# A change to a kernel

A Trainium2 kernel in Tile for eight cores. Each change is traced through the code before it is run; then its result is given, and at the end why.

## The inputs

From the reference program:

~~~python
D_MODEL = 1024
BATCH = 1
SEQ = 512
DEPTH = 1
N_MEM = 256
MEM_HEADS = 4
MEM_HEAD_DIM = 128
MEM_WIDTH = MEM_HEADS * MEM_HEAD_DIM
D_RNN = 3 * D_MODEL // 4
LRU_BLOCK = 64
N_LRU_BLOCKS = D_RNN // LRU_BLOCK
CONV_WIDTH = 4
LRU_C = 8.0
DIL_GROUPS = ((128, 1), (512, 4), (2048, 16))
N_DIL_GROUPS = len(DIL_GROUPS)
HEADS_PER_GROUP = 4
DIL_HEAD_DIM = 64
N_DIL_HEADS = N_DIL_GROUPS * HEADS_PER_GROUP
DIL_QKV_WIDTH = 3 * N_DIL_HEADS * DIL_HEAD_DIM
DIL_OUT_WIDTH = HEADS_PER_GROUP * DIL_HEAD_DIM
NUM_BUCKETS = 32
MAX_DISTANCE = 2048
N_BRANCHES = 3
D_FF = 4 * D_MODEL
EPS = 1e-6
NEG = -1e30
SPLITS = (D_RNN, 2 * D_RNN, 2 * D_RNN + DIL_QKV_WIDTH, 2 * D_RNN + DIL_QKV_WIDTH + MEM_WIDTH)
D_IN = 2 * D_RNN + DIL_QKV_WIDTH + MEM_WIDTH + N_BRANCHES * D_MODEL
kernel_name = "hybrid_rglru_dilated_attn_memxattn_block"
_drawn_inputs = setup_float32
def setup_float32(seed: int = 0) -> dict:
    key = jax.random.key(0)
    ks = jax.random.split(key, 24)
    f32 = jnp.float32
    def nrm(k, shape, fan_in):
        return jax.random.normal(k, shape, f32) * (fan_in ** -0.5)
    def gain(k, n):
        return 1.0 + 0.05 * jax.random.normal(k, (n,), f32)
    u = jax.random.uniform(ks[11], (D_RNN,), f32, 0.9, 0.999)
    sig = u ** (1.0 / LRU_C)
    lam = jnp.log(sig) - jnp.log1p(-sig)
    return {
        "x": jax.random.normal(ks[0], (BATCH, SEQ, D_MODEL), f32),
        "mem": jax.random.normal(ks[1], (BATCH, N_MEM, D_MODEL), f32),
        "g_mix": gain(ks[2], D_MODEL),
        "w_in": nrm(ks[3], (D_MODEL, D_IN), D_MODEL),
        "b_gate": 0.01 * jax.random.normal(ks[4], (N_BRANCHES * D_MODEL,), f32),
        "conv_w": nrm(ks[5], (CONV_WIDTH, D_RNN), CONV_WIDTH),
        "conv_b": 0.01 * jax.random.normal(ks[6], (D_RNN,), f32),
        "w_rg_a": nrm(ks[7], (N_LRU_BLOCKS, LRU_BLOCK, LRU_BLOCK), LRU_BLOCK),
        "b_rg_a": 0.01 * jax.random.normal(ks[8], (D_RNN,), f32),
        "w_rg_x": nrm(ks[9], (N_LRU_BLOCKS, LRU_BLOCK, LRU_BLOCK), LRU_BLOCK),
        "b_rg_x": 0.01 * jax.random.normal(ks[10], (D_RNN,), f32),
        "lru_lambda": lam,
        "w_lru_out": nrm(ks[12], (D_RNN, D_MODEL), D_RNN),
        "rel_bias": 0.1 * jax.random.normal(ks[13], (NUM_BUCKETS, N_DIL_HEADS), f32),
        "w_dil_out": nrm(ks[14], (DIL_OUT_WIDTH, D_MODEL), DIL_OUT_WIDTH),
        "g_mem": gain(ks[15], D_MODEL),
        "w_mem_kv": nrm(ks[16], (D_MODEL, 2 * MEM_WIDTH), D_MODEL),
        "w_mem_out": nrm(ks[17], (MEM_WIDTH, D_MODEL), MEM_WIDTH),
        "w_out": nrm(ks[18], (D_MODEL, D_MODEL), D_MODEL),
        "g_mlp": gain(ks[19], D_MODEL),
        "w_mlp_in": nrm(ks[20], (D_MODEL, D_FF), D_MODEL),
        "w_mlp_out": nrm(ks[21], (D_FF, D_MODEL), D_FF),
        "g_final": gain(ks[22], D_MODEL),
    }
def setup_float32(seed=0):
    import zlib
    import numpy as np
    out = dict(_drawn_inputs(seed))
    spreads = {}
    factors = {'g_mix': 2.949,
     'b_gate': 23.781,
     'conv_b': 3.254,
     'b_rg_a': 64.0,
     'b_rg_x': 57.903,
     'rel_bias': 6.605,
     'g_mem': 8.0,
     'g_mlp': 4.768}
    for name, (base, spread) in spreads.items():
        noise = np.random.default_rng([zlib.crc32(name.encode()), seed]).standard_normal(out[name].shape)
        drawn = base * np.exp(spread * noise) if base else spread * noise
        out[name] = __import__('jax').numpy.asarray(drawn.astype(out[name].dtype))
    for name, factor in factors.items():
        out[name] = (out[name] * factor).astype(out[name].dtype)
    return out
def setup_inputs():
    return {k: jnp.asarray(v).astype(jnp.bfloat16) for k, v in setup_float32(0).items()}
~~~

## The kernel

This version passes the check below.

~~~python
import math
import numpy as np
from contextlib import ExitStack
from concourse import mybir
import concourse.bass as bass
AF = mybir.ActivationFunctionType
ALU = mybir.AluOpType
AX = mybir.AxisListType
BF = mybir.dt.bfloat16
F32 = mybir.dt.float32
EPS = 1e-6
NEG = -1e30
def input_shard_spec():
    c8 = ("core_a", "core_b", "hbm")
    return {
        "w_lru_out": (None, c8),
        "w_dil_out": (None, c8),
        "w_mem_out": (None, c8),
        "w_out": (None, c8),
        "w_mlp_in": (None, c8),
        "w_mlp_out": (c8, None),
    }
def _bucket(d):
    d = np.asarray(d)
    df = np.maximum(d, 1).astype(np.float32)
    large = 16 + (np.log(df / np.float32(16)) / np.float32(math.log(128.0)) * np.float32(16)).astype(np.int32)
    large = np.minimum(large, 31)
    return np.where(d < 16, d, large)
def _strips():
    n = np.arange(256)
    m = 127 - n
    oh = np.zeros((33, 9 * 256), np.float32)
    for idx in range(9):
        if idx < 7:
            off = 4 * m + (3 - idx)
            ok = (off >= 0) & (off <= 128)
            b = _bucket(np.maximum(off, 0))
        else:
            ok = m >= 0
            if idx == 8:
                ok = ok & (m % 4 == 0)
            b = _bucket(np.maximum(m, 0) * 4)
        row = np.where(ok, b, 32)
        oh[row, idx * 256 + n] = 1.0
    return oh
def _bf16(a):
    import ml_dtypes
    return np.ascontiguousarray(a).astype(ml_dtypes.bfloat16)
def kernel(tc, ins, outs):
    nc = tc.nc
    out = outs[0]
    G = [list(range(8))]
    with ExitStack() as es:
        P = es.enter_context(tc.sbuf_pool(name="sb", bufs=1))
        W2 = es.enter_context(tc.sbuf_pool(name="wk", bufs=2))
        PS = es.enter_context(tc.psum_pool(name="ps", bufs=1))
        DR = es.enter_context(tc.tile_pool(name="dr", bufs=1, space=bass.MemoryType.DRAM))
        def T(shape, dt, name, tag=None):
            return P.tile(shape, dt, name=name, tag=tag or name)
        def MM(shape=(128, 512), dt=F32, name="mm"):
            return PS.tile(list(shape), dt, name=name, tag="mm", bufs=4)
        memall = T([128, 8, 256], BF, "memall")
        dilall = T([64, 8, 256], BF, "dilall")
        uall = [T([96, 8, 256], BF, f"uall{i}") for i in range(2)]
        mgall = [T([128, 8, 256], BF, f"mgall{i}") for i in range(2)]
        x2all = [T([128, 8, 256], BF, f"x2all{i}") for i in range(2)]
        rs = [T([128, 1024], BF, f"rs{i}") for i in range(3)]
        rs3 = [T([128, 512], BF, f"rs3{i}") for i in range(2)]
        fin = [T([128, 8, 256], BF, f"fin{i}") for i in range(2)]
        S, A, Q = nc.sync, nc.scalar, nc.gpsimd
        ET = mybir.EngineType
        es.enter_context(tc.manual_schedule(engines={ET.SP, ET.Activation, ET.PE, ET.DVE, ET.Pool}))
        x = ins["x"]
        xs = T([128, 4, 1024], BF, "xs")
        xv = x[0].rearrange("(i r) d -> i r d", r=4)
        tab = T([33, 12], BF, "tab")
        oh_d = nc.inline_tensor(_bf16(_strips()), name="onehot_strips")
        oh = T([33, 9 * 256], BF, "oh")
        V = T([8, 128], BF, "V")
        V2 = T([19, 128], BF, "V2")
        VR = T([8, 768], BF, "VR")
        nc.vector.memset(tab[:], NEG)
        for r in range(4):
            S.dma_start(out=xs[:, r, :], in_=xv[:, r, :])
        A.dma_start(out=tab[0:32, :], in_=ins["rel_bias"][:, :])
        A.dma_start(out=V[:, :], in_=ins["g_mix"].rearrange("(k p) -> k p", p=128))
        A.dma_start(out=VR[0:4, :], in_=ins["conv_w"][:, :])
        ident = T([128, 128], BF, "ident")
        Q.memset(ident[:], 1.0)
        Q.affine_select(ident[:], ident[:], pattern=[[-1, 128]], base=0, channel_multiplier=1,
                        compare_op=ALU.is_equal, fill=0.0)
        for j, nm in enumerate(("conv_b", "b_rg_a", "b_rg_x", "lru_lambda")):
            Q.dma_start(out=VR[4 + j:5 + j, :], in_=ins[nm][:].unsqueeze(0))
        junk = T([128, 512], BF, "junk")
        nc.vector.memset(junk[:], 0.0)
        pid = S.partition_id()
        h, odd, m_ = pid // 2, pid % 2, pid // 2
        pidp = nc.tensor.partition_id()
        hp, halfp = pidp // 2, pidp % 2
        pidv = nc.vector.partition_id()
        halfv, mv_ = pidv % 2, pidv // 2
        pida = A.partition_id()
        pidq = Q.partition_id()
        mq, oddq = pidq // 2, pidq % 2
        def warm(n, rhs, name):
            pw = MM(name="pw" + name)
            w = rhs.shape[-1]
            for _ in range(n):
                nc.tensor.matmul(pw[:, 0:w], lhsT=junk[:, 0:128], rhs=rhs, start=True, stop=True)
        warm(3, junk[:], "0")
        onesf = T([128, 128], F32, "onesf")
        nc.vector.memset(onesf[:], 1.0)
        wrg = []
        for nm in ("w_rg_a", "w_rg_x"):
            t = T([128, 96], BF, nm + "_s")
            nc.vector.memset(t[:], 0.0)
            wrg.append(t)
        xl = T([128, 515], BF, "xl")
        nc.vector.memset(xl[:, 0:3], 0.0)
        mhalf = T([128, 4], F32, "mhalf")
        nc.vector.memset(mhalf[:], -0.5)
        J = T([128, 128], BF, "J")
        Q.memset(J[:], 1.0)
        Q.affine_select(J[:], J[:], pattern=[[1, 128]], base=-127, channel_multiplier=1,
                        compare_op=ALU.is_equal, fill=0.0)
        wf = ins["w_rg_a"].rearrange("n a b -> (n a) b")
        Q.dma_start(out=wrg[0][0:64, 0:64], in_=wf[bass.ds((mq * 3 + oddq * 2) * 64, 64), :])
        Q.dma_start(out=wrg[0][64:96, 64:96], in_=wf[bass.ds((mq * 3 + 1) * 64 + oddq * 32, 32), bass.ds(oddq * 32, 32)])
        Q.dma_start(out=wrg[0][96:128, 64:96], in_=wf[bass.ds((mq * 3 + 1) * 64 + 32 - oddq * 32, 32), bass.ds(oddq * 32, 32)])
        wv_ = ins["w_in"].rearrange("(k p) c -> p k c", p=128)
        fbs = m_ * 192 + odd * 128
        hos = m_ * 192 + 64 + odd * 32
        hxs = m_ * 192 + 96 - odd * 32
        wxl = T([128, 8, 128], BF, "wxl")
        S.dma_start(out=wxl[:, :, 0:64], in_=wv_[:, :, bass.ds(fbs, 64)])
        S.dma_start(out=wxl[:, :, 64:96], in_=wv_[:, :, bass.ds(hos, 32)])
        S.dma_start(out=wxl[:, :, 96:128], in_=wv_[:, :, bass.ds(hxs, 32)])
        S.dma_start(out=oh[:], in_=oh_d[:, :])
        wgl = T([128, 8, 96], BF, "wgl")
        S.dma_start(out=wgl[:, :, 0:64], in_=wv_[:, :, bass.ds(fbs + 768, 64)])
        S.dma_start(out=wgl[:, :, 64:96], in_=wv_[:, :, bass.ds(hos + 768, 32)])
        S.dma_start(out=V2[0:8, :], in_=ins["g_mem"].rearrange("(k p) -> k p", p=128))
        S.dma_start(out=V2[8:16, :], in_=ins["g_mlp"].rearrange("(k p) -> k p", p=128))
        S.dma_start(out=V2[16:19, :], in_=ins["b_gate"].rearrange("(b d) -> b d", b=3)[:, bass.ds(pid * 128, 128)])
        wqk = T([128, 8, 6, 64], BF, "wqk")
        wvv = T([128, 8, 3, 64], BF, "wvv")
        for (i, col) in ((0, 0), (1, 256), (2, 768), (3, 1024), (4, 512), (5, 1280)):
            S.dma_start(out=wqk[:, :, i, :], in_=wv_[:, :, bass.ds(h * 64 + (1536 + col), 64)])
        ms = T([128, 2, 1024], BF, "ms")
        wqm = T([128, 8, 128], BF, "wqm")
        Bt = T([128, 7, 128], BF, "Bt")
        st_sb = T([1, 7 * 256], BF, "st_sb")
        st_d = DR.tile([1, 7 * 256], BF, name="st_d")
        stx = T([128, 2, 6], F32, "stx")
        hT = T([128, 8, 4, 128], BF, "hT")
        hTf = hT[:].rearrange("p k r i -> p k (r i)")
        tpx = [MM((128, 2, 4, 128), BF, f"tpx{j}") for j in range(4)]
        def sumsq(src, col):
            ja = W2.tile([128, 512], BF, name=f"ja{col}", tag="ja")
            jb = W2.tile([128, 512], BF, name=f"jb{col}", tag="jb")
            nc.scalar.activation(ja[:], src[:, 0:512], AF.Square, accum_out=stx[:, 0, col:col + 1])
            nc.vector.scalar_tensor_tensor(jb[:], src[:, 512:1024], 1.0, src[:, 512:1024], op0=ALU.mult,
                                           op1=ALU.mult, accum_out=stx[:, 1, col:col + 1])
        rst = T([128, 6], F32, "rst")
        r32 = T([128, 6], F32, "r32")
        vtt = PS.tile([128, 16], BF, name="vt", tag="sc", bufs=2)
        vt, vt2 = vtt[:, 0:8], vtt[:, 8:16]
        for r in range(4):
            for k in range(8):
                nc.tensor.transpose(tpx[k // 2][:, k % 2, r, :], xs[:, r, k * 128:(k + 1) * 128], ident[:])
            if r == 0:
                nc.tensor.transpose(vt, V[:], ident[0:8, 0:8])
            sumsq(xs[:, r, :], r)
        vec = T([128, 8], F32, "vec")
        nc.vector.tensor_copy(vec[:], vt)
        nc.vector.scalar_tensor_tensor(rst[:, 0:4], stx[:, 0, 0:4], 1024 * EPS, stx[:, 1, 0:4], op0=ALU.add, op1=ALU.add)
        Q.tensor_tensor(rst[:, 0:4], rst[:, 0:4], mhalf[:, 0:4], op=ALU.pow)
        wf = ins["w_rg_x"].rearrange("n a b -> (n a) b")
        Q.dma_start(out=wrg[1][0:64, 0:64], in_=wf[bass.ds((mq * 3 + oddq * 2) * 64, 64), :])
        Q.dma_start(out=wrg[1][64:96, 64:96], in_=wf[bass.ds((mq * 3 + 1) * 64 + oddq * 32, 32), bass.ds(oddq * 32, 32)])
        Q.dma_start(out=wrg[1][96:128, 64:96], in_=wf[bass.ds((mq * 3 + 1) * 64 + 32 - oddq * 32, 32), bass.ds(oddq * 32, 32)])
        for k in (0, 2, 1, 3, 4, 7, 5, 6):
            dst = hT[:, k, :, :]
            src = tpx[k // 2][:, k % 2, :, :]
            if k in (0, 1, 4, 5, 6):
                nc.vector.tensor_scalar(dst, src, vec[:, k:k + 1], None, op0=ALU.mult)
            else:
                nc.scalar.activation(dst, src, AF.Copy, scale=vec[:, k:k + 1])
        nc.vector.tensor_scalar(r32[:, 0:4], rst[:, 0:4], 32.0, None, op0=ALU.mult)
        vl = T([128, 8], F32, "vl")
        rbc = T([128, 512], F32, "rbc")
        dgh = T([128, 2, 4, 128], BF, "dgh")
        onesb = T([128, 128], BF, "onesb")
        Q.memset(onesb[:], 1.0)
        for r in range(4):
            nc.vector.tensor_scalar(dgh[:, 0, r, :], ident[:], r32[:, r:r + 1], None, op0=ALU.mult)
        VW = T([8, 128], BF, "VW")
        nc.vector.tensor_copy(VW[:, 0:64], VR[:, bass.ds(mv_ * 192 + halfv * 128, 64)])
        nc.vector.tensor_copy(VW[:, 64:96], VR[:, bass.ds(mv_ * 192 + 64 + halfv * 32, 32)])
        nc.vector.tensor_copy(VW[:, 96:128], VR[:, bass.ds(mv_ * 192 + 96 - halfv * 32, 32)])
        for r in range(4):
            nc.vector.scalar_tensor_tensor(dgh[:, 1, r, :], ident[:], r32[:, r:r + 1], dgh[:, 0, r, :], op0=ALU.mult, op1=ALU.subtract)
        ps_xl = MM(name="ps_xl")
        for n, k in enumerate((0, 2, 1, 3, 4, 5, 7, 6)):
            nc.tensor.matmul(ps_xl[:], lhsT=wxl[:, k, :], rhs=hTf[:, k, :], start=n == 0, stop=n == 7)
        ob = (1 - halfp) * 512
        pb0 = PS.tile([1, 1024], F32, name="pb0", tag="sc", bufs=2)
        t0_ = tab[:, bass.ds(hp, 1)]
        nc.tensor.matmul(pb0[:, 0:512], lhsT=t0_, rhs=oh[:, bass.ds(ob, 512)], start=True, stop=True)
        nc.tensor.matmul(pb0[:, 512:1024], lhsT=t0_, rhs=oh[:, bass.ds(ob + 512, 512)], start=True, stop=True)
        nc.tensor.transpose(vt2, VW[:], ident[0:8, 0:8])
        prx = MM(name="prx")
        for j in range(2):
            nc.tensor.matmul(prx[:], lhsT=onesb[:], rhs=dgh[:, j, :, :].rearrange("p r i -> p (r i)"), start=j == 0, stop=j == 1)
        nc.scalar.copy(rbc[:], prx[:])
        nc.vector.tensor_copy(vl[:], vt2)
        sp = T([128, 4], F32, "sp")
        nc.scalar.activation(sp[:, 0:1], vl[:, 7:8], AF.Abs)
        nc.scalar.activation(sp[:, 1:2], sp[:, 0:1], AF.Exp, scale=-1.0)
        nc.scalar.activation(sp[:, 1:2], sp[:, 1:2], AF.Ln, bias=1.0)
        dum = T([1, 1], F32, "dum")
        nc.scalar.activation(dum[:], mhalf[0:1, 0:1], AF.Gelu_apprx_tanh)
        psg = MM((96, 512), F32, "ps_gl")
        for k in range(8):
            nc.tensor.matmul(psg[:], lhsT=wgl[:, k, :], rhs=hTf[:, k, :], start=k == 0, stop=k == 7)
        pb1 = PS.tile([1, 768], F32, name="pb1", tag="sc", bufs=2)
        nc.tensor.matmul(pb1[:, 0:256], lhsT=t0_, rhs=oh[:, bass.ds(ob + 1024, 256)], start=True, stop=True)
        nc.tensor.matmul(pb1[:, 256:512], lhsT=tab[:, bass.ds(hp + 4, 1)], rhs=oh[:, 1792:2048], start=True, stop=True)
        nc.tensor.matmul(pb1[:, 512:768], lhsT=tab[:, bass.ds(hp + 8, 1)], rhs=oh[:, 2048:2304], start=True, stop=True)
        cdiag = T([128, 4, 128], BF, "cdiag")
        for k in range(4):
            nc.vector.tensor_scalar(cdiag[:, k, :], ident[:], vl[:, k:k + 1], None, op0=ALU.mult)
        nc.vector.tensor_tensor(xl[:, 3:515].rearrange("p (i r) -> p r i", r=4), ps_xl[:].rearrange("p (r i) -> p r i", r=4),
                                rbc[:].rearrange("p (r i) -> p r i", r=4), op=ALU.mult)
        S.dma_start(out=ms[:], in_=ins["mem"][0].rearrange("(t p) d -> p t d", p=128))
        for g in range(3):
            S.dma_start(out=wvv[:, :, g, :], in_=wv_[:, :, bass.ds(h * 64 + (1536 + 1536 + g * 256), 64)])
        gsb = T([96, 512], BF, "gsb")
        nc.vector.tensor_tensor(gsb[:], psg[:], rbc[0:96, :], op=ALU.mult)
        nc.vector.tensor_copy(st_sb[:, 1024:1792], pb1[:])
        hb = T([128, 5], F32, "hb")
        nc.vector.tensor_scalar(hb[:, 3:5], vl[:, 5:7], 0.5, None, op0=ALU.mult)
        nc.vector.tensor_scalar(sp[:, 2:3], vl[:, 7:8], -1.0, 0.0, op0=ALU.mult, op1=ALU.max)
        c4 = T([128, 2], F32, "c4")
        nc.vector.tensor_scalar(c4[:, 0:1], sp[:, 2:3], sp[:, 1:2], 4.0, op0=ALU.add, op1=ALU.mult)
        nc.vector.tensor_scalar(c4[:, 1:2], c4[:, 0:1], -1.0, None, op0=ALU.mult)
        rbh = T([128, 256], F32, "rbh")
        nc.vector.tensor_copy(rbh[:], rbc[:, bass.ds(halfv * 256, 256)])
        rmine = T([128, 2], F32, "rmine")
        nc.vector.tensor_copy(rmine[:], r32[:, bass.ds(halfv * 2, 2)])
        smq = T([128, 2], F32, "smq")
        nc.vector.tensor_scalar(smq[:], rmine[:], float(128 ** -0.5), None, op0=ALU.mult)
        cc = es.enter_context(tc.collective(replica_groups=G, sems=15,
                           shared_outs=[t[:] for t in (memall, dilall, *uall, *mgall, *x2all, *rs, *rs3, *fin)]))
        ps = MM(name="ps_conv")
        for k in range(4):
            nc.tensor.matmul(ps[:], lhsT=cdiag[:, k, :], rhs=xl[:, k:k + 512], start=k == 0, stop=k == 3)
        xc = T([128, 512], BF, "xc")
        nc.scalar.activation(xc[:], ps[:], AF.Identity, bias=vl[:, 4:5])
        nc.scalar.copy(st_sb[:, 0:1024], pb0[:])
        S.dma_start(out=st_d[:], in_=st_sb[:])
        S.dma_start(out=wqm[:], in_=wv_[:, :, bass.ds(h * 128 + 3840, 128)])
        st0 = st_d[0, :]
        S.dma_start(out=Bt[:], in_=bass.AP(st0.tensor, st0.offset, [[1, 128], [256, 7], [1, 128]]))
        wkv = T([128, 8, 2, 128], BF, "wkv")
        wkvv = ins["w_mem_kv"].rearrange("(k p) c -> p k c", p=128)
        for j in range(2):
            S.dma_start(out=wkv[:, :, j, :], in_=wkvv[:, :, bass.ds(h * 128 + j * 512, 128)])
        wgt = T([128, 8, 3, 128], BF, "wgt")
        for b in (1, 0, 2):
            S.dma_start(out=wgt[:, :, b, :], in_=wv_[:, :, bass.ds(pid * 128 + (4352 + b * 1024), 128)])
        wdo = T([64, 4, 128], BF, "wdo")
        S.dma_start(out=wdo[:], in_=ins["w_dil_out"].rearrange("(k p) c -> p k c", p=64))
        wlo = T([96, 4, 2, 128], BF, "wlo")
        wl = ins["w_lru_out"].rearrange("(m q) c -> q m c", q=192)
        S.dma_start(out=wlo[:, :, 0, :], in_=wl[0:96])
        S.dma_start(out=wlo[0:64, :, 1, :], in_=wl[128:192])
        S.dma_start(out=wlo[64:96, :, 1, :], in_=wl[96:128])
        wmo = T([128, 4, 128], BF, "wmo")
        S.dma_start(out=wmo[:], in_=ins["w_mem_out"].rearrange("(k p) c -> p k c", p=128))
        wo = T([128, 8, 128], BF, "wo")
        S.dma_start(out=wo[:], in_=ins["w_out"].rearrange("(p k) c -> p k c", k=8))
        w1 = T([128, 8, 512], BF, "w1")
        w1v = ins["w_mlp_in"].rearrange("(k p) c -> p k c", p=128)
        for j in range(4):
            S.dma_start(out=w1[:, 2 * j:2 * j + 2, :], in_=w1v[:, 2 * j:2 * j + 2, :])
        gfb = T([128, 256], BF, "gfb")
        g = ins["g_final"]
        for c in range(4):
            S.dma_start(out=gfb[c::4, :], in_=bass.AP(g, c * 256, [[0, 32], [1, 256]]))
        en = np.zeros((128, 135), np.float32)
        for q in range(128):
            en[q, 8 * (q % 16) + 7] = 1.0
        cmb_n = (np.arange(128)[:, None] // 4 == np.arange(128)[None, :] // 4).astype(np.float32)
        E_d = nc.inline_tensor(_bf16(en), name="sel_e")
        C_d = nc.inline_tensor(cmb_n, name="comb_rows")
        Esel = T([128, 135], BF, "Esel")
        S.dma_start(out=Esel[:], in_=E_d[:, :])
        comb = T([128, 128], F32, "comb")
        S.dma_start(out=comb[:], in_=C_d[:, :])
        hm = [hTf[:, k, bass.ds(halfp * 256, 256)] for k in range(8)]
        ps_q01 = MM((128, 256), F32, "ps_q01")
        for k in range(8):
            nc.tensor.matmul(ps_q01[:], lhsT=wqk[:, k, 0:2, :], rhs=hm[k], start=k == 0, stop=k == 7)
        psa = MM((96, 512), F32, "ps_ra")
        nc.tensor.matmul(psa[:], lhsT=wrg[0][:], rhs=xc[:], start=True, stop=True)
        psi = MM((96, 512), F32, "ps_ri")
        nc.tensor.matmul(psi[:], lhsT=wrg[1][:], rhs=xc[:], start=True, stop=True)
        thr = T([96, 512], F32, "thr")
        thi = T([96, 512], F32, "thi")
        nc.scalar.activation(thr[:], psa[:], AF.Tanh, scale=0.5, bias=hb[0:96, 3:4])
        la = T([96, 512], F32, "la")
        nc.scalar.activation(thi[:], psi[:], AF.Tanh, scale=0.5, bias=hb[0:96, 4:5])
        tl = T([96, 512], F32, "tl")
        q01 = T([64, 2, 256], BF, "q01")
        for j in range(2):
            nc.vector.scalar_tensor_tensor(q01[:, j, :], ps_q01[64 * j:64 * j + 64, :], 0.125, rbh[64 * j:64 * j + 64, :],
                                           op0=ALU.mult, op1=ALU.mult)
        gl = T([96, 512], BF, "gl")
        nc.scalar.activation(gl[:], gsb[:], AF.Gelu_apprx_tanh)
        Q.tensor_scalar(gl[:], gl[:], 0.5, None, op0=ALU.mult)
        for t in range(2):
            jm = W2.tile([128, 1024], BF, name="jm", tag="jm")
            nc.vector.scalar_tensor_tensor(jm[:], ms[:, t, :], 1.0, ms[:, t, :], op0=ALU.mult, op1=ALU.mult,
                                           accum_out=stx[:, 0, 4 + t:5 + t])
        nc.scalar.activation(la[:], thr[:], AF.Exp, scale=c4[0:96, 1:2], bias=c4[0:96, 1:2])
        nc.scalar.activation(tl[:], thr[:], AF.Tanh, scale=c4[0:96, 0:1], bias=c4[0:96, 0:1])
        k0T = T([64, 512], BF, "k0T")
        k1T = T([64, 256], BF, "k1T")
        ps = MM(name="ps_k01")
        for k in range(8):
            nc.tensor.matmul(ps[:], lhsT=wqk[:, k, 2:4, :], rhs=hTf[:, k, :], start=k == 0, stop=k == 7)
        m2 = T([96, 512], F32, "m2")
        nc.vector.tensor_scalar(rst[:, 4:6], stx[:, 0, 4:6], 1024 * EPS, None, op0=ALU.add)
        Q.tensor_tensor(rst[:, 4:6], rst[:, 4:6], mhalf[:, 0:2], op=ALU.pow)
        Q.tensor_tensor(m2[:], la[:], la[:], op=ALU.mult)
        nc.vector.tensor_tensor(k0T[:], ps[0:64, :], rbc[0:64, :], op=ALU.mult)
        nc.vector.tensor_tensor(k1T[:], ps[64:128, bass.ds(halfv * 256, 256)], rbh[64:128, :], op=ALU.mult)
        q2T = T([64, 256], BF, "q2T")
        k2T = T([64, 256], BF, "k2T")
        ps = MM((128, 256), F32, "ps_qk2")
        for k in range(8):
            nc.tensor.matmul(ps[:], lhsT=wqk[:, k, 4:6, :], rhs=hm[k], start=k == 0, stop=k == 7)
        nc.vector.scalar_tensor_tensor(q2T[:], ps[0:64, :], 0.125, rbh[0:64, :], op0=ALU.mult, op1=ALU.mult)
        nc.vector.tensor_tensor(k2T[:], ps[64:128, :], rbh[64:128, :], op=ALU.mult)
        nc.vector.tensor_scalar(r32[:, 4:6], rst[:, 4:6], 32.0, None, op0=ALU.mult)
        dgam = T([128, 2, 128], F32, "dgam")
        for r in range(2):
            nc.vector.tensor_scalar(dgam[:, r, :], ident[:], r32[:, 4 + r:5 + r], None, op0=ALU.mult)
        v0 = T([128, 4, 64], BF, "v0")
        ps_v0 = MM((128, 4, 64), F32, "ps_v0")
        for r in range(4):
            for k in range(8):
                nc.tensor.matmul(ps_v0[:, r, :], lhsT=hT[:, k, r, :], rhs=wvv[:, k, 0, :], start=k == 0, stop=k == 7)
        v12 = T([128, 2, 2, 64], BF, "v12")
        ps_v12 = MM((128, 2, 2, 64), F32, "ps_v12")
        for t in range(2):
            for k in range(8):
                nc.tensor.matmul(ps_v12[:, t, :, :], lhsT=hTf[:, k, bass.ds(halfp * 256 + t * 128, 128)],
                                 rhs=wvv[:, k, 1:3, :], start=k == 0, stop=k == 7)
        ix = T([96, 512], F32, "ix")
        for r in range(4):
            nc.scalar.activation(v0[:, r, :], ps_v0[:, r, :], AF.Copy, scale=r32[:, r:r + 1])
        nc.vector.scalar_tensor_tensor(ix[:], thi[:], 1.0, xc[0:96, :], op0=ALU.add, op1=ALU.mult)
        nc.vector.scalar_tensor_tensor(m2[:], m2[:], 1.0, tl[:], op0=ALU.add, op1=ALU.mult)
        for t in range(2):
            nc.scalar.activation(v12[:, t, :, :], ps_v12[:, t, :, :], AF.Copy, scale=rmine[:, t:t + 1])
        nc.scalar.activation(m2[:], m2[:], AF.Sqrt)
        Q.tensor_tensor(ix[:], ix[:], m2[:], op=ALU.mult)
        memT = T([128, 8, 2, 128], BF, "memT")
        memTf = memT[:].rearrange("p k t i -> p k (t i)")
        vt3 = MM((128, 19), BF, "vt3")
        nc.tensor.transpose(vt3[:], V2[:], ident[0:19, 0:19])
        vec2 = T([128, 19], F32, "vec2")
        nc.vector.tensor_copy(vec2[:], vt3[:])
        nc.vector.tensor_scalar(hb[:, 0:3], vec2[:, 16:19], 0.5, None, op0=ALU.mult)
        tpm = [MM((128, 4, 2, 128), BF, f"tpm{j}") for j in range(2)]
        for t in range(2):
            for k in range(8):
                nc.tensor.transpose(tpm[k // 4][:, k % 4, t, :], ms[:, t, k * 128:(k + 1) * 128], ident[:])
        rbm = T([128, 256], F32, "rbm")
        prm = MM((128, 256), F32, "prm")
        for r in range(2):
            nc.tensor.matmul(prm[:, r * 128:(r + 1) * 128], lhsT=onesf[:], rhs=dgam[:, r, :], start=True, stop=True)
        for k in range(8):
            dst = memT[:, k, :, :]
            src = tpm[k // 4][:, k % 4, :, :]
            nc.vector.tensor_scalar(dst, src, vec2[:, k:k + 1], None, op0=ALU.mult)
        nc.scalar.copy(rbm[:], prm[:])
        nc.scalar.activation(dum[:], mhalf[0:1, 0:1], AF.Tanh)
        scs = []
        for t in range(2):
            sc = PS.tile([128, 768], F32, name="sc", tag="sc", bufs=2)
            tt = slice(t * 128, (t + 1) * 128)
            nc.tensor.matmul(sc[:, 0:512], lhsT=J[:], rhs=Bt[:, 1 - t:5 - t, :], start=True, stop=False)
            nc.tensor.matmul(sc[:, 512:768], lhsT=J[:], rhs=Bt[:, 5:7, :], start=True, stop=False)
            scs.append(sc)
        for t in range(2):
            sc, tt = scs[t], slice(t * 128, (t + 1) * 128)
            nc.tensor.matmul(sc[:, 0:512], lhsT=q01[:, 0, tt], rhs=k0T[:], start=False, stop=True)
            nc.tensor.matmul(sc[:, 512:640], lhsT=q01[:, 1, tt], rhs=k1T[:, tt], start=False, stop=False)
            nc.tensor.matmul(sc[:, 640:768], lhsT=q2T[:, tt], rhs=k2T[:, tt], start=False, stop=True)
        qmT = T([128, 256], F32, "qmT")
        ps = MM((128, 256), F32, "ps_qm")
        for k in range(8):
            nc.tensor.matmul(ps[:], lhsT=wqm[:, k, :], rhs=hm[k], start=k == 0, stop=k == 7)
        pbs, sms = [], []
        kmT = T([128, 256], F32, "kmT")
        ps_km = MM((128, 256), F32, "ps_km")
        for k in range(8):
            nc.tensor.matmul(ps_km[:], lhsT=wkv[:, k, 0, :], rhs=memTf[:, k, :], start=k == 0, stop=k == 7)
        for t in range(2):
            sm = W2.tile([128, 4], F32, name="sm", tag="sm")
            nc.vector.tensor_reduce(sm[:, 0:1], scs[t][:], axis=AX.X, op=ALU.max)
            nc.vector.tensor_scalar(sm[:, 1:2], sm[:, 0:1], -1.0, None, op0=ALU.mult)
            pb = W2.tile([128, 768], BF, name="pb", tag="pbt")
            nc.scalar.activation(pb[:], scs[t][:], AF.Exp, bias=sm[:, 1:2], accum_out=sm[:, 2:3])
            pbs.append(pb)
            sms.append(sm)
            if t == 0:
                nc.scalar.copy(qmT[:], ps[:])
        nc.vector.tensor_tensor(kmT[:], ps_km[:], rbm[:], op=ALU.mult)
        for t in range(2):
            nc.vector.reciprocal(sms[t][:, 3:4], sms[t][:, 2:3])
            nc.vector.tensor_scalar(pbs[t][:], pbs[t][:], sms[t][:, 3:4], None, op0=ALU.mult)
        gth = T([128, 3, 512], BF, "gth")
        hv = [slice(0, 256), slice(256, 512)]
        def gate_mm(b, t):
            ps = MM(shape=(128, t.stop - t.start), name="ps_gt")
            for k in range(8):
                nc.tensor.matmul(ps[:], lhsT=wgt[:, k, b, :], rhs=hTf[:, k, t], start=k == 0, stop=k == 7)
            return ps
        def gate_act(b, t, ps):
            zg = W2.tile([128, 512], F32, name="zg", tag="zg")
            nc.vector.tensor_tensor(zg[:, t], ps[:], rbc[:, t], op=ALU.mult)
            nc.scalar.activation(gth[:, b, t], zg[:, t], AF.Tanh, scale=0.5, bias=hb[:, b:b + 1])
        odil = T([64, 256], BF, "odil")
        tps, pos = [], []
        def dil_tp(t):
            tp = MM((128, 6, 128), BF, "tpp")
            for b in range(6):
                nc.tensor.transpose(tp[:, b, :], pbs[t][:, b * 128:(b + 1) * 128], ident[:])
            PT = W2.tile([128, 6, 128], BF, name="PT", tag="PT")
            nc.vector.tensor_copy(PT[:], tp[:])
            tps.append(PT)
        po_d = MM((64, 2, 128), F32, "po")
        def dil_pv(t):
            for b in range(6):
                vv = v0[:, b, :] if b < 4 else v12[:, t, b - 4, :]
                nc.tensor.matmul(po_d[:, t, :], lhsT=vv, rhs=tps[t][:, b, :], start=b == 0, stop=b == 5)
        pg1 = gate_mm(1, hv[0])
        dil_tp(0)
        scms = []
        for t in range(2):
            scm = PS.tile([128, 256], F32, name="scm", tag="sc", bufs=2)
            nc.tensor.matmul(scm[:], lhsT=qmT[:, t * 128:(t + 1) * 128], rhs=kmT[:], start=True, stop=True)
            scms.append(scm)
        vm = T([128, 2, 128], BF, "vm")
        ps_vm = MM((128, 2, 128), F32, "ps_vm")
        for t in range(2):
            for k in range(8):
                nc.tensor.matmul(ps_vm[:, t, :], lhsT=memT[:, k, t, :], rhs=wkv[:, k, 1, :], start=k == 0, stop=k == 7)
        pbm, smm = [], []
        for t in range(2):
            sm = W2.tile([128, 4], F32, name="smm", tag="smm")
            nc.vector.tensor_reduce(sm[:, 0:1], scms[t][:], axis=AX.X, op=ALU.max)
            nc.vector.tensor_scalar(sm[:, 1:2], sm[:, 0:1], smq[:, t:t + 1], -1.0, op0=ALU.mult, op1=ALU.mult)
            pb = W2.tile([128, 256], BF, name="pbm", tag="pbm")
            nc.scalar.activation(pb[:], scms[t][:], AF.Exp, bias=sm[:, 1:2], scale=smq[:, t:t + 1], accum_out=sm[:, 2:3])
            pbm.append(pb)
            smm.append(sm)
        for t in range(2):
            nc.scalar.activation(vm[:, t, :], ps_vm[:, t, :], AF.Copy, scale=r32[:, 4 + t:5 + t])
        hl = T([96, 512], F32, "hl")
        u = T([96, 512], BF, "u")
        nc.vector.tensor_tensor_scan(hl[:], la[:], ix[:], 0.0, op0=ALU.mult, op1=ALU.add)
        Q.tensor_tensor(u[:].rearrange("p (r i) -> p r i", r=4), gl[:].rearrange("p (r i) -> p r i", r=4),
                                hl[:].rearrange("p (i r) -> p r i", r=4), op=ALU.mult)
        for t in range(2):
            nc.vector.reciprocal(smm[t][:, 3:4], smm[t][:, 2:3])
            nc.vector.tensor_scalar(pbm[t][:], pbm[t][:], smm[t][:, 3:4], None, op0=ALU.mult)
        dil_tp(1)
        dil_pv(0)
        omem = T([128, 256], BF, "omem")
        tp = MM((128, 2, 2, 128), BF, "tpm2")
        for t in range(2):
            for b in range(2):
                nc.tensor.transpose(tp[:, t, b, :], pbm[t][:, b * 128:(b + 1) * 128], ident[:])
        PTm = T([128, 2, 2, 128], BF, "PTm")
        nc.vector.tensor_copy(PTm[:], tp[:])
        dil_pv(1)
        nc.scalar.copy(odil[:].rearrange("p (t q) -> p t q", t=2), po_d[:])
        tx = PS.tile([128, 4, 128], BF, name="txr", tag="sc", bufs=2)
        for r in range(4):
            nc.tensor.transpose(tx[:, r, :], xs[:, r, bass.ds(pidp * 128, 128)], ident[:])
        xT = T([128, 512], BF, "xT")
        po = MM((128, 2, 128), F32, "pom")
        for t in range(2):
            for b in range(2):
                nc.tensor.matmul(po[:, t, :], lhsT=vm[:, b, :], rhs=PTm[:, t, b, :], start=b == 0, stop=b == 1)
        nc.scalar.copy(omem[:].rearrange("p (t q) -> p t q", t=2), po[:])
        gate_act(1, hv[0], pg1)
        nc.scalar.copy(xT[:], tx[:].rearrange("p r i -> p (r i)"))
        pg0 = gate_mm(0, hv[0])
        gate_act(0, hv[0], pg0)
        def fold(k0, k1):
            for k in range(k0, k1):
                nc.vector.tensor_scalar(w1[:, k, :], w1[:, k, :], vec2[:, 8 + k:9 + k], None, op0=ALU.mult)
        fold(0, 3)
        pg2 = gate_mm(2, hv[0])
        gate_act(2, hv[0], pg2)
        fold(3, 6)
        if True:
            sem = list(cc.sems)
            def bc(dst, src, **kw):
                sm_ = sem.pop(0)
                inc = cc.remote_dma_broadcast_einops(dst, src, remote_sem=sm_, **kw)
                cc.wait_inc(sm_, inc, acquire=[dst])
            AG = dict(repeat="R p f -> S p R f")
            bc(uall[0][:], u[:, hv[0]], **AG)
            bc(dilall[:], odil[:], **AG)
            bc(memall[:], omem[:], **AG)
            bc(uall[1][:], u[:, hv[1]], **AG)
            w2 = T([128, 4, 1024], BF, "w2")
            w2v = ins["w_mlp_out"].rearrange("(k p) c -> p k c", p=128)
            for j in range(2):
                Q.dma_start(out=w2[:, j, :], in_=w2v[:, j, :])
            dv = dilall[:].rearrange("p (h f) t -> p h f t", f=2)
            mv = memall[:].rearrange("p (h f) t -> p h f t", f=2)
            m_d = T([128, 512], F32, "m_d", "thr")
            m_l = T([128, 512], F32, "m_l", "thi")
            m_m = T([128, 512], F32, "m_m", "tl")
            mg = T([128, 512], BF, "mg")
            def branch(w, src, n, t, nm):
                py = MM((128, 256), name=nm)
                for j in range(n):
                    nc.tensor.matmul(py[:], lhsT=w(j), rhs=src(j), start=j == 0, stop=j == n - 1)
                return py
            def merge_l(i):
                t = hv[i]
                py = branch(lambda j: wlo[:, j // 2, j % 2, :], lambda j: uall[i][:, j, :], 8, t, "ps_yl")
                nc.vector.scalar_tensor_tensor(m_l[:, t], gth[:, 0, t], 1.0, py[:], op0=ALU.add, op1=ALU.mult)
            def merge_d(i):
                t = hv[i]
                py = branch(lambda j: wdo[:, j, :], lambda j: dv[:, j, i, :], 4, t, "ps_yd")
                nc.vector.scalar_tensor_tensor(m_d[:, t], gth[:, 1, t], 1.0, py[:], op0=ALU.add, op1=ALU.mult)
                nc.vector.tensor_tensor(m_l[:, t], m_l[:, t], m_d[:, t], op=ALU.add)
            def merge_m(i):
                t = hv[i]
                py = branch(lambda j: wmo[:, j, :], lambda j: mv[:, j, i, :], 4, t, "ps_ym")
                nc.vector.scalar_tensor_tensor(m_m[:, t], gth[:, 2, t], 1.0, py[:], op0=ALU.add, op1=ALU.mult)
                nc.vector.tensor_tensor(mg[:, t], m_l[:, t], m_m[:, t], op=ALU.add)
                bc(mgall[i][:], mg[:, t], repeat="R (a b) f -> S (R a) b f", sizes={"a": 16})
            x2 = T([128, 512], BF, "x2")
            def resid(i):
                px2 = MM((128, 256), F32, "ps_x2")
                for j in range(8):
                    nc.tensor.matmul(px2[:], lhsT=wo[:, j, :], rhs=mgall[i][:, j, :], start=j == 0, stop=j == 7)
                nc.vector.scalar_tensor_tensor(x2[:, hv[i]], px2[:], 0.5, xT[:, hv[i]], op0=ALU.mult, op1=ALU.add)
                bc(x2all[i][:], x2[:, hv[i]], **AG)
            merge_l(0)
            merge_d(0)
            merge_m(0)
            for b in (0, 2):
                pg = gate_mm(b, hv[1])
                gate_act(b, hv[1], pg)
                if b == 0:
                    fold(6, 8)
            for j in range(2, 4):
                Q.dma_start(out=w2[:, j, :], in_=w2v[:, j, :])
            merge_l(1)
            resid(0)
            gate_act(1, hv[1], gate_mm(1, hv[1]))
            merge_d(1)
            merge_m(1)
            epst = T([128, 2], F32, "epst")
            nc.vector.memset(epst[:], EPS)
            nc.scalar.activation(epst[:, 1:2], epst[:, 0:1], AF.Sqrt)
            x2o = [T([128, 8, 16, 2, 4], BF, f"x2o{i}") for i in range(2)]
            for i in range(2):
                Q.memset(x2o[i][:], 0.0)
            hid = T([128, 4, 512], BF, "hid", "oh")
            snd = T([128, 4, 1024], BF, "snd", "xs")
            ss = [T([128, 8], F32, f"ss{i}") for i in range(2)]
            x2t = [T([128, 256], F32, f"x2t{i}") for i in range(2)]
            x3 = [T([128, 256], F32, f"x3{i}") for i in range(2)]
            yo = [T([128, 256], BF, f"yo{i}") for i in range(2)]
            jk = T([128, 256], BF, "jk")
            ov = out[0].rearrange("s d -> (s d)").rearrange("(p x f) -> p x f", p=128, x=2)
            def up(i, f):
                ps = MM((128, 256), F32, "ps_h")
                for k in range(8):
                    nc.tensor.matmul(ps[:], lhsT=w1[:, k, f * 128:(f + 1) * 128], rhs=x2all[i][:, k, :], start=k == 0, stop=k == 7)
                rl = W2.tile([128, 256], BF, name="rl", tag="rl")
                nc.scalar.activation(rl[:], ps[:], AF.Relu)
                nc.vector.tensor_tensor(hid[:, f, hv[i]], rl[:], rl[:], op=ALU.mult)
            def own(i):
                for c in range(4):
                    for r in range(2):
                        nc.vector.tensor_copy(x2o[i][:, 2 * c:2 * c + 2, :, r, c],
                                              x2all[i][:, 2 * c:2 * c + 2, bass.ds(pidv * 16 + r * 128, 16)])
            def own_mm(i):
                px = PS.tile([128, 256], F32, name="ps_xo", tag="sc", bufs=2)
                for kk in range(2):
                    for c in range(4):
                        nc.tensor.matmul(px[:, kk * 128:(kk + 1) * 128],
                                         lhsT=x2o[i][:, 2 * c + kk].rearrange("p a r c -> p (a r c)"),
                                         rhs=ident[:], start=c == 0, stop=c == 3)
                nc.vector.tensor_copy(x2t[i][:], px[:])
                nc.scalar.activation(jk[:], x2t[i][:], AF.Square, accum_out=ss[i][:, 0:1])
            def own_stat(i):
                pc = MM((128, 1), F32, "ps_c")
                nc.tensor.matmul(pc[:], lhsT=comb[:], rhs=ss[i][:, 0:1], start=True, stop=True)
                nc.vector.tensor_scalar(ss[i][:, 1:2], pc[:], 1.0 / 1024, EPS, op0=ALU.mult, op1=ALU.add)
                nc.vector.reciprocal(ss[i][:, 2:3], ss[i][:, 1:2])
            def down(r, dh):
                ps = MM(name="ps_o")
                for f in range(4):
                    nc.tensor.matmul(ps[:], lhsT=hid[:, f, r * 128:(r + 1) * 128],
                                     rhs=w2[:, f, dh * 512:(dh + 1) * 512], start=f == 0, stop=f == 3)
                d0 = dh * 512
                if r == 3:
                    nc.vector.tensor_copy(snd[:, r, d0:d0 + 256], ps[:, 0:256])
                    nc.scalar.copy(snd[:, r, d0 + 256:d0 + 512], ps[:, 256:512])
                    bc(rs3[dh][:], snd[:, r, d0:d0 + 512], rearrange="R (S a) f -> S (R a) f")
                elif dh == 0:
                    nc.vector.tensor_copy(snd[:, r, 0:512], ps[:])
                else:
                    nc.scalar.copy(snd[:, r, 512:1024], ps[:])
                    bc(rs[r][:], snd[:, r, :], rearrange="R (S a) f -> S (R a) f")
            def total(i):
                prs = PS.tile([128, 256], F32, name="prs", tag="sc", bufs=2)
                for n in range(8):
                    r, c = n // 4, n % 4
                    t = 4 * r + c
                    if 2 * i + r < 3:
                        src = rs[2 * i + r][:, c * 256:(c + 1) * 256]
                    else:
                        src = rs3[c // 2][:, (c % 2) * 256:(c % 2 + 1) * 256]
                    nc.tensor.matmul(prs[:], lhsT=Esel[:, 7 - t:135 - t], rhs=src, start=n == 0, stop=n == 7)
                nc.vector.scalar_tensor_tensor(x3[i][:], prs[:], ss[i][:, 2:3], x2t[i][:], op0=ALU.mult, op1=ALU.add)
                nc.scalar.activation(jk[:], x3[i][:], AF.Square, accum_out=ss[i][:, 3:4])
            def norm(i):
                pc2 = MM((128, 1), F32, "ps_c2")
                nc.tensor.matmul(pc2[:], lhsT=comb[:], rhs=ss[i][:, 3:4], start=True, stop=True)
                nc.scalar.activation(ss[i][:, 5:6], pc2[:], AF.Sqrt, scale=1.0 / 1024, bias=epst[:, 0:1])
                nc.vector.reciprocal(ss[i][:, 7:8], ss[i][:, 5:6])
                nc.vector.scalar_tensor_tensor(yo[i][:], x3[i][:], ss[i][:, 7:8], gfb[:], op0=ALU.mult, op1=ALU.mult)
                bc(fin[i][:], yo[i][:], repeat="R (a b) f -> S (R a) b f", sizes={"a": 16})
            def store(i):
                (S if i else Q).dma_start(out=ov[:, i, :], in_=fin[i][:].rearrange("p b f -> p (b f)"))
            up(0, 0)
            up(0, 1)
            own(0)
            up(0, 2)
            resid(1)
            up(0, 3)
            own_mm(0)
            down(0, 0)
            own_stat(0)
            down(0, 1)
            down(1, 0)
            down(1, 1)
            up(1, 0)
            own(1)
            up(1, 1)
            up(1, 2)
            total(0)
            up(1, 3)
            own_mm(1)
            norm(0)
            down(2, 0)
            own_stat(1)
            down(2, 1)
            down(3, 0)
            down(3, 1)
            store(0)
            total(1)
            norm(1)
            store(1)
~~~

## The check

Each version is built for the chip and then run in the instruction-level simulator with its race detector on. The run must end, and the outputs must be finite and agree with the reference within bounds. A version can fail by a data race, a semaphore race, a deadlock, NaN or inf, wrong values, a read of memory that it has not written, or a refusal by the build. The simulator fills memory that was never written with NaN and refuses most reads of bytes that still belong to an earlier tile. Tile gives a tile its slot at its first write; tiles of one tag take their slots in the order in which the code first writes them, while other ready work may be reordered; a deadlock over slots is found when the kernel is built.

## Change 1, to the kernel above

~~~diff
--- before.py
+++ after.py
@@ -1,4 +1,5 @@
 import math
+from concourse.replica_groups import get_cc_xor_peer_info
 import numpy as np
 from contextlib import ExitStack
 from concourse import mybir
@@ -66,7 +67,7 @@
         x2all = [T([128, 8, 256], BF, f"x2all{i}") for i in range(2)]
         rs = [T([128, 1024], BF, f"rs{i}") for i in range(3)]
         rs3 = [T([128, 512], BF, f"rs3{i}") for i in range(2)]
-        fin = [T([128, 8, 256], BF, f"fin{i}") for i in range(2)]
+        fin = [nc.dram_tensor(f"fin{i}", [8, 128, 256], BF).ap() for i in range(2)]
         S, A, Q = nc.sync, nc.scalar, nc.gpsimd
         ET = mybir.EngineType
         es.enter_context(tc.manual_schedule(engines={ET.SP, ET.Activation, ET.PE, ET.DVE, ET.Pool}))
@@ -251,7 +252,7 @@
         smq = T([128, 2], F32, "smq")
         nc.vector.tensor_scalar(smq[:], rmine[:], float(128 ** -0.5), None, op0=ALU.mult)
         cc = es.enter_context(tc.collective(replica_groups=G, sems=15,
-                           shared_outs=[t[:] for t in (memall, dilall, *uall, *mgall, *x2all, *rs, *rs3, *fin)]))
+                           shared_outs=[t[:] for t in (memall, dilall, *uall, *mgall, *x2all, *rs, *rs3)] + fin))
         ps = MM(name="ps_conv")
         for k in range(4):
             nc.tensor.matmul(ps[:], lhsT=cdiag[:, k, :], rhs=xl[:, k:k + 512], start=k == 0, stop=k == 3)
@@ -517,6 +518,17 @@
                 inc = cc.remote_dma_broadcast_einops(dst, src, remote_sem=sm_, **kw)
                 cc.wait_inc(sm_, inc, acquire=[dst])
             AG = dict(repeat="R p f -> S p R f")
+            def to_first(dst, src):
+                sm_ = sem.pop(0)
+                for arm in tc.SwitchCoreId([ET.Pool], n=128):
+                    r = arm.logical % 8
+                    to = get_cc_xor_peer_info(arm.logical, r, node_id_4=arm.node_id_4)
+                    cc.remote_dma(dst[r], src, remote_sem=sm_, pid=to.peer_pid, routing_id=to.peer_routing_id,
+                                  dma_engine_mask=to.peer_dma_mask)
+                    if r == 0:
+                        inc = sum(bin(get_cc_xor_peer_info(arm.logical + j, j, node_id_4=arm.node_id_4).peer_dma_mask).count("1")
+                                  for j in range(8))
+                        cc.wait_inc(sm_, inc, acquire=[dst])
             bc(uall[0][:], u[:, hv[0]], **AG)
             bc(dilall[:], odil[:], **AG)
             bc(memall[:], omem[:], **AG)
@@ -646,9 +658,10 @@
                 nc.scalar.activation(ss[i][:, 5:6], pc2[:], AF.Sqrt, scale=1.0 / 1024, bias=epst[:, 0:1])
                 nc.vector.reciprocal(ss[i][:, 7:8], ss[i][:, 5:6])
                 nc.vector.scalar_tensor_tensor(yo[i][:], x3[i][:], ss[i][:, 7:8], gfb[:], op0=ALU.mult, op1=ALU.mult)
-                bc(fin[i][:], yo[i][:], repeat="R (a b) f -> S (R a) b f", sizes={"a": 16})
+                to_first(fin[i], yo[i][:])
             def store(i):
-                (S if i else Q).dma_start(out=ov[:, i, :], in_=fin[i][:].rearrange("p b f -> p (b f)"))
+                with tc.If((pid if i else pidq) == 0):
+                    (S if i else Q).dma_start(out=ov[:, i, :], in_=fin[i].rearrange("s p f -> (s p f)").rearrange("(a b) -> a b", a=128))
             up(0, 0)
             up(0, 1)
             own(0)
~~~

### Trace

1. Hunks in order.
- An import of `get_cc_xor_peer_info`.
- `fin` changes from two SBUF tiles [128, 8, 256] to two DRAM tensors [8, 128, 256] bf16, 524288 bytes each. SBUF shrinks by 4096 bytes a partition for each tile.
- `shared_outs` receives `+ fin`, which are APs already.
- `to_first` is added. It takes one semaphore per call, branches on core id on Pool, issues `cc.remote_dma`, and waits only in arms with `r == 0`.
- `norm` calls `to_first(fin[i], yo[i][:])`.
- `store` is placed under `tc.If((pid if i else pidq) == 0)` and reads `fin[i]` through a flat view.
- PSUM banks and PSUM pool tags are unchanged.

2. Does the semaphore list still cover the calls? `sems=15`. The pops are `uall` 2, `dilall` 1, `memall` 1, `mgall` 2, `x2all` 2, `rs` 3, `rs3` 2 and `fin` 2, which is 15. In `to_first`, `sm_ = sem.pop(0)` stands before the arm loop, so 128 arms share one semaphore and the pop happens once per call. The pops happen in code order, identical on every core, so sender and receiver name the same semaphore. This closes.

3. Who is the peer? In an arm, `r = arm.logical % 8`, and the call takes `(arm.logical, r)`. For logical 0 the xor distance is 0 and the peer is core 0 itself. For logical 3 it is 3 ^ 3 = 0. For logical 7 it is 7 ^ 7 = 0. For logical 13, r = 5 and 13 ^ 5 = 8, the first core of that group of eight. So every sender addresses the first core of its group, and `dst[r]` gives each sender a distinct slab of 65536 bytes. No two writers share bytes.

4. Does the waited total match the increments? The receiver sums, for j in 0..7, the bits in the mask of `get_cc_xor_peer_info(arm.logical + j, j, ...)`. In the receiving arm `arm.logical` is a multiple of 8, so `arm.logical + j` is sender j, with the same distance j that this sender uses. The sender passes exactly that mask as `dma_engine_mask`. The Trainium skill's DMA page has each participating engine's last descriptor add one to the semaphore after that engine's data, so a count of one per mask bit is consistent with full landing. How `cc.remote_dma` counts is not printed. If each engine adds one, the wait needs every sender's every engine, and no smaller set of increments can meet it. The `inc` is computed only in arms where it is used, so no name is unset.

5. Does waiting in several arms accumulate? Arms with `r == 0` among 128 are 0, 8, ..., 120, sixteen in all, each emitting `cc.wait_inc(sm_, inc, acquire=[dst])`. Only one arm executes on a given core. Whether the builder keeps a running expected value across arms is not in the printed lines. For the non-first cores nothing increments their copy of `sm_`, and nothing there waits on it, so no stall follows.

6. Layout, by hand. Before, `"R (a b) f -> S (R a) b f"` with a = 16 put row p = a*8 + b of sender R at partition R*16 + a, column b*256 + f. The store sent that row to `ov[R*16 + a, i, :]`, 2048 elements wide. Now element (s, p, f) has flat index s*32768 + p*256 + f. With p = a*8 + b this is (s*16 + a)*2048 + b*256 + f. The view `"(a b) -> a b"` with a = 128 gives 262144 / 128 = 2048 columns, so row s*16 + a and column b*256 + f. For sender 5, p = 19, f = 7: a = 2, b = 3, old row 82, column 775. New flat index is 163840 + 4864 + 7 = 168711 = 82*2048 + 775. Equal. The shapes [128, 2048] agree with `ov[:, i, :]`.

7. Operand legality. `yo[i]` is SBUF bf16 [128, 256], and `dst[r]` is DRAM bf16 [128, 256], so there is no cast. The store is DRAM to DRAM, bf16 to bf16, on SP or on Pool, and PSUM is untouched. Each contiguous run is at least 512 bytes. `pid` is SP's register and `pidq` is Pool's, and each matches the engine that issues in its `If`, so no engine branches on another engine's value.

8. Can the Pool wait block something it depends on? On core 0, `norm(0)` now holds a Pool wait inside an arm, and Pool must later send `rs[2]` and `rs3`. The wait needs `fin[0]` sends from all cores. Each of these needs `total(0)`, which reads `rs[0]`, `rs[1]` and `x2t[0]`. The `rs` sends come from `down(0, 1)` and `down(1, 1)`, both earlier than `norm(0)` in code, on core 0 as well. Remote cores therefore reach their `fin[0]` send without core 0's later Pool work. For `fin[1]`, the needed `rs[2]` and `rs3` sends precede `norm(1)` on Pool. `store(0)` also sits behind only that first wait. No cycle appears.

9. Is each read of `fin` ordered after the landed writes? `store(0)` is issued by Pool after Pool's wait in `norm(0)`. `store(1)` is issued by SP, while the branch is `SwitchCoreId([ET.Pool], ...)`. The order must come from `acquire=[dst]` making the Pool wait a write of `fin[1]`, on which the SP read depends. `acquire` names the whole `dst`, so it covers all eight slabs. `fin` is a raw `nc.dram_tensor`, not a pool tile, so the dependency rests on access tracking of that tensor. It is listed in `shared_outs`, which ties it to the collective. This is the most exposed edge, and nothing printed breaks it.

10. First access and reuse. `fin[0]` and `fin[1]` each have one round of writes and one reader, so no earlier read of theirs can be overrun by a remote write. Every one of the 8 * 65536 bytes is written before core 0's read. Other cores never read their own `fin`. The source `yo[i]` is per-i and never rewritten, so a send in flight cannot see a later write. The Trainium skill's hazard between crossbar transposes and remote writes does not arise, because no DMA transpose is in the code.

11. Output on cores other than the first. The previous code stored the full result on every core, while now only `pid == 0` stores. If each core's `out` were compared, seven copies would stay unwritten and read as NaN. How the check gathers outputs is not printed. The check speaks only of "the outputs", and no printed line demands eight copies.

12. Weighing. Indices, masks, semaphore counts and ordering agree on all traced paths. The residual risks are the unwritten copies of `out` (NaN), then the SP read of `fin[1]` (race), then a builder refusal over waits in arms. The riskiest new access is SP's read of `fin[1]`, closed by `cc.wait_inc(sm_, inc, acquire=[dst])`. The forecast is a pass, with moderate confidence.

Verdict before the run: it passes the check (chance of passing: 62 in 100).

### Result

The version passed the check.

## Why change 1 passed

A near version produced NaN or inf:

~~~text
concourse.bass_interp.WorkerFailure: Worker process crashed during simulation: 2 (exit code 1), 3 (exit code 1), 4 (exit code 1), 5 (exit code 1), 7 (exit code 1), 8 (exit code 1)
Worker 2 raised bass_rust.NonfiniteError: fin0 has 262144 nan elements, 100%
(The other workers' errors are in this exception's `raised`, and on stderr.)
~~~

From that version to this one:

~~~diff
--- before.py
+++ after.py
@@ -661,5 +661,6 @@
                 to_first(fin[i], yo[i][:])
             def store(i):
-                (S if i else Q).dma_start(out=ov[:, i, :], in_=fin[i].rearrange("s p f -> (s p f)").rearrange("(a b) -> a b", a=128))
+                with tc.If((pid if i else pidq) == 0):
+                    (S if i else Q).dma_start(out=ov[:, i, :], in_=fin[i].rearrange("s p f -> (s p f)").rearrange("(a b) -> a b", a=128))
             up(0, 0)
             up(0, 1)
~~~

The near version broke because cores read a `fin` that nobody fills. In `to_first`, every arm sends `src` to `dst[r]` on the peer at xor distance `r`. By the trace's reading, that peer is the first core of the group, so `fin` is filled on one core alone.

`with tc.If((pid if i else pidq) == 0):` keeps every other core from reading its own copy. The near version differs only by lacking that line. Its message, `fin0 has 262144 nan elements, 100%`, counts 8 * 128 * 256, all of `fin0`, on worker 2: memory never written. Workers 2, 3, 4, 5, 7 and 8 are listed as crashed. The message does not map workers to cores. The rule that unwritten memory is NaN comes from the check's statement.

On core 0 the read is safe because of what `cc.wait_inc` declares. The call executes nothing, but this core's later accesses of `acquire=[dst]` wait for the count. `store` comes after the arms join, so it waits for the largest announced total, `inc` of the `r == 0` arm, summed over all eight senders. The join pads the other arms, so cores that receive nothing do not stall at the end of the kernel. The flat view keeps the old layout: row `s*16 + a`, column `b*256 + f`.

On a chip. No chip run of this version is shown, and a pass in the simulator leaves that open.

The trace in hindsight. Step 10 decided it ("Other cores never read their own `fin`"), with step 6 for layout.

Step 5 is false: "nothing increments their copy of `sm_`, and nothing there waits on it". The join pads those arms, and the kernel's end waits for announced counts.

Step 8 is false: "`norm(0)` now holds a Pool wait inside an arm". The call executes nothing and holds no engine. Pool meets the count of `fin[0]` only at `store(0)`, which the code places after the `rs[2]` and `rs3` sends, so the step's conclusion of no cycle stands.

Step 9 is false: "issued by Pool after Pool's wait in `norm(0)`". Both stores are held by `acquire=[dst]`. The same error is in step 9's "making the Pool wait a write of `fin[1]`" and in step 1's "waits only in arms with `r == 0`": the arm only declares a count.

Steps 3 and 4 rest on helpers not printed, steps 5 and 9 on builder behaviour. The pass settles step 11's doubt: seven unstored copies of `out` are accepted. It also settles step 12's doubts, in the simulator.

To carry over. When an all-core broadcast becomes a send to one core, check that every read of the destination is restricted to that core, and that this read depends on a count covering all senders.
